# A change to a kernel

A Trainium2 kernel in raw Bass. Each change is traced through the code before it is run; then its result is given, and at the end why.

## The inputs

From the reference program:

~~~python
D_MODEL = 1024
BATCH = 1
SEQ = 512
DEPTH = 1
PLE_DIM = 256
D_FF = 2816
N_HEADS = 8
N_KV_HEADS = 2
HEAD_DIM = 64
HEADS_PER_GROUP = N_HEADS // N_KV_HEADS
NSA_WIDTH = N_HEADS * HEAD_DIM
KV_WIDTH = N_KV_HEADS * HEAD_DIM
S5_WIDTH = D_MODEL - NSA_WIDTH
S5_GROUP = 16
S5_GROUPS = S5_WIDTH // S5_GROUP
S5_STATE = 64
CMP_LEN = 32
CMP_STRIDE = 16
CMP_HIDDEN = 256
SEL_BLOCK = 64
SEL_TOPK = 16
WINDOW = 512
Q_BLOCK = 128
ROPE_THETA = 10000.0
RMS_EPS = 1e-6
NEG = -1e30
BIG = 1e9
IN_COLS = NSA_WIDTH + 6 * KV_WIDTH + 3 * N_HEADS + S5_WIDTH
DEPTH_2 = 2
D_RG = D_MODEL
RG_HEADS = 8
RG_HEAD_DIM = D_RG // RG_HEADS
D_ML = D_MODEL
ML_HEADS = 4
ML_HEAD_DIM = D_ML // ML_HEADS
D_MIX = D_RG + D_ML
D_IN = 2 * D_RG + 3 * D_ML
CONV_WIDTH = 4
RG_C = 8.0
ML_CHUNK = 128
EPS = 1e-6
_drawn_inputs = setup_inputs
def setup_inputs(seed=0):
    out = dict(first_inputs(seed))
    for name, value in second_inputs(seed + 1).items():
        if name != "x":
            out[name + "_2"] = value
    return out
def setup_inputs(seed=0):
    import zlib
    import numpy as np
    out = dict(_drawn_inputs(seed))
    spreads = {}
    factors = {'norm_ffn1': 2.755,
     'norm_mix': 3.773,
     'cmp_pe_k': 8.0,
     'cmp_pe_v': 3.057,
     's5_a_re': 64.0,
     's5_a_im': 2.874,
     's5_log_dt': 2.899,
     's5_b_re': 4.05,
     's5_b_im': 4.067,
     's5_c_re': 4.102,
     's5_c_im': 4.021,
     's5_b_glu': 8.0,
     'norm_ffn2': 3.112,
     'norm_ple': 6.803,
     'norm_g_2': 8.0,
     'rg_conv_b_2': 5.302,
     'rg_w_a_2': 2.871,
     'rg_b_a_2': 23.766,
     'rg_b_x_2': 8.0,
     'ml_conv_b_2': 8.0,
     'ml_w_if_2': 8.0,
     'ml_norm_g_2': 8.0,
     'final_g_2': 8.15}
    for name, (base, spread) in spreads.items():
        noise = np.random.default_rng([zlib.crc32(name.encode()), seed]).standard_normal(out[name].shape)
        drawn = base * np.exp(spread * noise) if base else spread * noise
        out[name] = jnp.asarray(drawn.astype(out[name].dtype))
    for name, factor in factors.items():
        out[name] = (out[name] * factor).astype(out[name].dtype)
    return out
~~~

## The kernel

This version passes the check below. Parts that the changes do not touch are left out, as marked.

~~~python
from contextlib import ExitStack
import numpy as np
import concourse.bass as bass
from concourse import mybir
ALU = mybir.AluOpType
ACT = mybir.ActivationFunctionType
F32 = mybir.dt.float32
F32R = mybir.dt.float32r
AXX = mybir.AxisListType.X
P = 128
T = 512
KD = 8
NEG = -1e30
EPS = 1e-6
# ... lines 15 to 20 left out
VEC_AT = {}
_n = 0
for _name, _w in VEC_COLS:
    VEC_AT[_name] = (_n, _w)
# ... lines 25 to 57 left out
        for part in (0, 2, 1):
# ... lines 59 to 65 left out
class Queue:
    def __init__(self, sem):
        self.sem, self.n, self.ops, self.seen = sem, 0, [], {}
    def wait(self, *tokens):
# ... lines 70 to 79 left out
    def __call__(self, fn, *tokens, sig=True):
        self.wait(*tokens)
# ... lines 82 to 88 left out
    def last(self):
        return (self.sem, self.n)
def program(nc, D, out):
    ctx = ExitStack()
    with ctx:
# ... lines 94 to 99 left out
        def sb(name, n, dt=F32):
            at[0] += (n + 7) // 8 * 8
            return place(name, at[0] - (n + 7) // 8 * 8, n, dt)
        def tiles_(t):
            return t[:, :].rearrange("p (k t) -> p k t", t=T)
        H = tiles_(sb("H", KD * T))
        at_hn = at[0]
        HNH, HNL = tiles_(sb("HNH", KD * T, F32R)), tiles_(sb("HNL", KD * T, F32R))
        HX = place("HX", at_hn, 2 * KD * T)
        TMPf = sb("TMP", 4 * T)
        TMP = tiles_(TMPf)
        SQf = sb("SQ", 2 * T)
        SQ = tiles_(SQf)
        ACC = sb("ACC", T)[:, :]
        RSf = sb("RS", 2 * T)
        RS, RR = RSf[:, 0:T], RSf[:, T:2 * T]
        CONST = sb("CONST", NCONST)
# ... lines 117 to 123 stand in the diff
        AR = sb("AR", NAR)
        NSLOT, SLOT = 3, 1408
        RAW = sb("RAW", NSLOT * SLOT)
        NW = 3
        WHI, WLO = sb("WHI", NW * SLOT, F32R), sb("WLO", NW * SLOT, F32R)
        assert base + 4 * at[0] <= 229344, at[0]
        HIDH, HIDL = tiles_(place("HIDH", at_ar + 7168, 11 * T, F32R)), tiles_(place("HIDL", at_ar + 7168 + 11 * T, 11 * T, F32R))
        YRH, YRL = tiles_(place("YRH", at_ar + 8224, 8 * T, F32R)), tiles_(place("YRL", at_ar, 8 * T, F32R))
        PS = [ctx.enter_context(nc.psum_tensor(f"PS{b}", [P, T], F32)) for b in range(8)]
        def const(name):
            a, w = CONST_AT[name]
            return CONST[:, a:a + w]
        def vec(name, i=None, n=1):
            a, w = VEC_AT[name]
            return VEC[:, a:a + w] if i is None else VEC[:, a + i:a + i + n]
        COS, SIN, IDENT, ONES, ROT = (const(n) for n in ("cos", "sin", "ident", "ones", "rot"))
# ... lines 140 to 143 left out
        slot_free = [[] for _ in range(NSLOT)]
        w_free = [[] for _ in range(NW)]
# ... lines 146 to 149 left out
        def fetch():
# ... lines 151 to 154 left out
            src = D[name] if i is None else D[name][i]
# ... lines 156 to 158 left out
            sp.ops.append(lambda e: e.dma_start(raw, src).then_inc(slot_sem[s], 16))
            tok = (slot_sem[s], 16 * (k // NSLOT + 1))
# ... lines 161 to 166 left out
            hi, lo = WHI[:, w * SLOT:w * SLOT + n], WLO[:, w * SLOT:w * SLOT + n]
            th = A(act, hi, raw, ACT.Copy, tok, w_free[w])
            tl = TT(dve, lo, raw, hi.bitcast(F32), ALU.subtract, th)
# ... lines 170 to 190 left out
        def chunk(name, i, shape):
            raw, s, tok = ask(name, i, False)
# ... lines 193 to 196 left out
        def wchunk(name, i, k, m=P):
            hi, lo, w, th, tl = ask(name, i, True)
            return shaped(hi, (k, m)), shaped(lo, (k, m)), w, th, tl
        def wrelease(w, *tokens):
            w_free[w] = list(tokens)
            ahead()
        own = [0]
        def load(dst, src, q=sp, *tokens):
            s = sem(f"s_ld{own[0]}")
            own[0] += 1
            q.wait(*tokens)
            q.ops.append(lambda e: e.dma_start(dst, src).then_inc(s, 16))
            return (s, 16)
        banks = [(b, []) for b in range(7)]
        STAT = PS[7]
        def take():
            b, tokens = banks.pop(0)
            pe.wait(*tokens)
            return b
        def give(b, *tokens):
            banks.append((b, list(tokens)))
        def mm(o, l, r, start=True, stop=True, *tokens, sig=False):
            return pe(lambda e: e.matmul(o, l, r, start=start, stop=stop, skip_group_check=True), *tokens, sig=sig)
        def tr(o, i, ident, *tokens, sig=False):
            return pe(lambda e: e.transpose(o, i, ident), *tokens, sig=sig)
        def dense(o, lhs, rhs, wtok, xtoks):
            n = len(lhs)
            t = None
            for k in range(n):
                t = mm(o, lhs[k], rhs[k], k == 0, k == n - 1, wtok if k == 0 else None, xtoks[k], sig=k == n - 1)
            return t
        def dense3(o, w, xh, xl, xt, off=0, n=None, start=True, stop=True):
            hi, lo, _, th, tl = w
# ... lines 230 to 236 left out
        def A(q, o, i, f, *tokens, **kw):
            return q(lambda e: e.activation(o, i, f, **kw), *tokens)
        def TT(q, o, a, b, op, *tokens):
            return q(lambda e: e.tensor_tensor(o, a, b, op), *tokens)
        def TS(q, o, a, s1, s2, op0, op1, *tokens):
            if op1 is None:
                return q(lambda e: e.tensor_scalar(o, a, s1, None, op0), *tokens)
            return q(lambda e: e.tensor_scalar(o, a, s1, s2, op0, op1), *tokens)
        def STT(o, a, s, b, op0, op1, *tokens):
            return dve(lambda e: e.scalar_tensor_tensor(out=o, in0=a, scalar=s, in1=b, op0=op0, op1=op1), *tokens)
        def RECIP(o, i, *tokens):
            return dve(lambda e: e.reciprocal(o, i), *tokens)
        def bc(ap, axis, shape):
            return ap.unsqueeze(axis).to_broadcast(shape)
        M_, A_, S_ = ALU.mult, ALU.add, ALU.subtract
        def everyone():
            return [pe.last, act.last, dve.last, pool.last]
        def ar(at, *shape):
            n = int(np.prod(shape))
            assert at + n <= NAR, (at, shape)
            v = AR[:, at:at + n]
            if len(shape) == 2:
                v = v.rearrange("p (a b) -> p a b", b=shape[1])
            if len(shape) == 3:
                v = v.rearrange("p (a b c) -> p a b c", b=shape[1], c=shape[2])
            return v
        t_vec = load(VEC[:, :], D["vecs"])
        t_xs = [load(H[:, 2 * c:2 * c + 2, :], D["xT"][:, 2 * c:2 * c + 2, :], act) for c in range(4)]
        t_const = load(CONST[:, :], D["consts"], act)
        HT = [t_xs[k // 2] for k in range(KD)]
        HNHk, HNLk = [HNH[:, k, :] for k in range(KD)], [HNL[:, k, :] for k in range(KD)]
        sq_free = [None, None]
        acc_free = [None]
        first = {}
        def square(k, acc, tok, scale=1.0):
            if k == 0:
                first[id(acc)] = A(act, acc, H[:, k, :], ACT.Square, tok, acc_free[0], scale=scale)
                return first[id(acc)]
# ... lines 275 to 280 stand in the diff
            return t
        def rstd(dst, src, n, *tokens):
            t = TS(dve, dst, src, 1.0 / n, EPS, M_, A_, *tokens)
# ... lines 284 to 304 stand in the diff
            l = STT(HNL[:, k, :], H[:, k, :], gain, HNH[:, k, :].bitcast(F32), M_, S_, h)
            return h, l
        def need_rs(*readers):
            if rs["acc"] is not None:
                t = colsum(ACC, rs["acc"])
                rs["acc"] = None
                rs["tok"], stat_free[0] = rstd(RS, STAT[:, :], 1024.0, t, *readers)
                acc_free[0] = t
            return rs["tok"]
        def next_norm(name, xt, free):
            def post(m):
                t = square(m, ACC, HT[m])
                xt[m] = split_x(m, vec(name, m), HT[m], free())
                if m == KD - 1:
                    rs["acc"] = t
            return post
        CB = ar(5120, 1024)
        ada_at = [0]
        ada_c = []
        def ada_start(t):
            t_c = load(CB, D["c"].partition_broadcast(P), act, t)
# ... lines 326 to 330 left out
        def ada():
# ... lines 332 to 335 left out
            pool.ops.append(lambda e: e.dma_start(w, D["w_ada"][c]).then_inc(ada_sem[c % 2], 16))
            t = dve(lambda e: e.tensor_tensor_reduce(
                out=w, in0=w, in1=CB, scale=1.0, scalar=0.0, op0=M_, op1=A_,
                accum_out=MOD[:, c:c + 1]), (ada_sem[c % 2], 16 * (c // 2 + 1)), ada_c)
            ada_free[c % 2] = [t]
        tmp_free = [[], [], [], []]
        HIDHk, HIDLk = [HIDH[:, k, :] for k in range(11)], [HIDL[:, k, :] for k in range(11)]
        def ffn(w13, w2, xt, post, pre=None, side=lambda half, i: None):
            hid_free = pre
            for half in range(2):
                hidt = []
                for mi in range(11):
                    bs = []
# ... lines 349 to 386 left out
        CpR, CpI = ar(6144, 16, 32), ar(6656, 16, 32)
# ... lines 388 to 394 left out
        def s5_params():
            dt, x, th, k, r, cs, sn, t1, t2, arr, aii, br, bi, den = (sm(i) for i in range(14))
# ... lines 397 to 464 left out
        def softplus_neg(dst, x):
            y, z, z2, acc, t1 = (LA[:, 16 * i:16 * i + 16] for i in range(5))
# ... lines 467 to 501 left out
        V_ = [[ar(at_v, 2, T) for at_v in pair] for pair in ((9216, 10240), (11264, 12288))]
# ... lines 503 to 505 left out
        CE = CEf.rearrange("p (a b c) -> p a b c", b=8, c=32)
        Q = ar(13312, 4, T)
        KC, KSL, KW, VCT = (AR[:, 15360 + T * i:15360 + T * (i + 1)] for i in range(4))
# ... lines 509 to 529 left out
        tiles = w_in_tiles()
# ... lines 531 to 542 left out
        def s5():
            temps = [SQ[:, 0, :], SQ[:, 1, :], RR, ACC]
            temp_free = [[sq_free[0], sq_free[1], acc_free[0]] for _ in range(4)]
            c_done = [None] * 2
            d_at = VEC_AT["s5_d"][0]
            def f4(x):
                return x.rearrange("p (c t) -> p c t", t=P)
            def tables(t16):
                return bc(TC[:, t16, :], 1, [P, 4, P]), bc(TSN[:, t16, :], 1, [P, 4, P])
            def drive(b, j):
                t16 = 2 * b + j
# ... lines 554 to 558 left out
                vr, vi = V_[b % 2][0][:, j, :], V_[b % 2][1][:, j, :]
                c4, s4 = tables(t16)
                k1, k2 = 2 * j, 2 * j + 1
                t1, t2 = temps[k1], temps[k2]
                d1 = TT(dve, f4(vr), f4(PS[bR][:, :]), c4, M_, tR, c_done[b % 2], t_s5, t_pre)
                d2 = TT(dve, f4(t1), f4(PS[bI][:, :]), s4, M_, tI, temp_free[k1])
                d3 = TT(dve, f4(vi), f4(PS[bI][:, :]), c4, M_)
                d4 = TT(dve, f4(t2), f4(PS[bR][:, :]), s4, M_, temp_free[k2])
                give(bR, d4)
                give(bI, d3)
                e1 = TT(pool, vr, vr, t1, A_, d1, d2)
                e2 = TT(pool, vi, vi, t2, S_, d3, d4)
                temp_free[k1], temp_free[k2] = [e1], [e2]
                return e1, e2
            def scan(b, c, vt, carry):
                cols = slice(P * c, P * c + P)
                for j in range(2):
                    rho = RHO[:, 2 * b + j:2 * b + j + 1].to_broadcast([P, P])
                    for z in range(2):
                        v = V_[b % 2][z][:, j, cols]
                        ini = 0.0 if c == 0 else E3[:, z, j:j + 1]
                        sc = dve(lambda e, v=v, rho=rho, ini=ini: e.tensor_tensor_scan(
                            out=v, data0=rho, data1=v, initial=ini, op0=M_, op1=A_), vt[j][z], carry)
                if c == 3:
                    return sc, None
                lr_, li_ = V_[b % 2][0][:, :, P * c + P - 1], V_[b % 2][1][:, :, P * c + P - 1]
                ce, se = TC[:, 2 * b:2 * b + 2, P - 1], TSN[:, 2 * b:2 * b + 2, P - 1]
                TT(dve, E1[:, 0, :], lr_, ce, M_, sc)
                TT(dve, E1[:, 1, :], lr_, se, M_)
                TT(dve, E2[:, 0, :], li_, se, M_)
                t = TT(dve, E2[:, 1, :], li_, ce, M_)
                TT(dve, E3[:, 0, :], E1[:, 0, :], E2[:, 0, :], S_, t)
                return sc, TT(dve, E3[:, 1, :], E1[:, 1, :], E2[:, 1, :], A_)
            def back(b, j, sc):
                vr, vi = V_[b % 2][0][:, j, :], V_[b % 2][1][:, j, :]
                c4, s4 = tables(2 * b + j)
# ... lines 595 to 631 stand in the diff
                    for j in range(2):
# ... lines 633 to 639 stand in the diff
        def s5_step(n=1):
            for _ in range(n):
                next(s5g, None)
        def rope(b, t, dst, scale, q):
            a = STT(TMP[:, q, :], PS[b][:, :], scale, RS, M_, M_, t, r, tmp_free[q])
            give(b, a)
            def rest():
                b2 = take()
                t2 = mm(PS[b2][:, :], ROT, TMP[:, q, :], True, True, a, t_const, sig=True)
                p1 = TT(pool, dst, TMP[:, q, :], COS, M_, a, t_pre)
                d = TT(dve, TMP[:, q, :], PS[b2][:, :], SIN, M_, t2, p1)
                give(b2, d)
                d2 = TT(pool, dst, dst, TMP[:, q, :], A_, d)
                tmp_free[q] = [d2]
                return d2
# ... lines 655 to 657 left out
        def pairs_of(z):
            src, tok = (KC, kt["kc"]) if z == 0 else (VCT, kt["vc"])
            lt = []
            for g in range(2):
                lt.append(load(XAp[0:64, g, :], src[64 * g:64 * g + 64, :], act, tok, xa[0], t_pre))
                lt.append(load(XAp[64:128, g, 0:T - 1], src[64 * g:64 * g + 64, 1:T], act))
# ... lines 664 to 671 left out
        def compress(z):
            bs = [take(), take()]
# ... lines 674 to 712 left out
        for i, (nm, dst) in enumerate(names):
# ... lines 714 to 729 left out
        bs = [take() for _ in range(4)]
        for z in range(2):
            hi, lo, wi, th, tl = wchunk("w_inV", z, 4, 280)
            for tt in range(4):
                o = PS[bs[tt]][:, 0:280]
                for k in range(4):
                    kk = 4 * z + k
# ... lines 737 to 752 left out
        def weigh():
# ... lines 754 to 773 left out
            for qt in range(4):
                t2 = TT(dve, CE[:, qt, :, 0:31], CE[:, qt, :, 0:31], bc(c01[:, qt, 0:31], 1, [P, 8, 31]), M_, t)
# ... lines 776 to 787 left out
        def scores(i, kind, qt):
            nk = P * (qt + 1)
            K_ = KSL if kind == 1 else KW
            bs = [take(), take()]
# ... lines 792 to 806 left out
            def scale():
# ... lines 808 to 875 left out
        tmp_free = [[x for y in pt_free for x in y] for _ in range(4)]
# ... lines 877 to 880 left out
        for m in range(4):
            w, s, wt = chunk("w_glu", m, (4, P))
            b = take()
            t = dense(PS[b][:, :], [w[:, k, :] for k in range(4)], [U[:, k, :] for k in range(4)], wt, ot[4:8])
            release(s, t)
            a = A(act, TMP[:, m, :], PS[b][:, :], ACT.Sigmoid, t, tmp_free[m], bias=vec("b_glu", m))
            give(b, a)
            sg.append(a)
        for m in range(4):
            ot[4 + m] = TT(dve, U[:, m, :], U[:, m, :], TMP[:, m, :], M_, sg[m], t)
            tmp_free[m] = [ot[4 + m]]
        att_done = everyone()
        xt = [None] * KD
        post = next_norm("norm_ffn2", xt, lambda: att_done)
        rhs = [Q[:, i, :] for i in range(4)] + [U[:, i, :] for i in range(4)]
        for m in range(KD):
            w, s, wt = chunk("w_out", m, (8, P))
            b = take()
            t = dense(PS[b][:, :], [w[:, k, :] for k in range(8)], rhs, wt, ot)
            release(s, t)
            HT[m] = TT(dve, H[:, m, :], PS[b][:, :], H[:, m, :], A_, t, HT[m])
            give(b, HT[m])
            post(m)
        xt_ple = [None] * KD
        WP = ar(0, 2, 1024)
        PT_ = ar(2048, 2, T)
        t_wp = load(AR[:, 0:2048], D["w_ple"], sp, att_done)
# ... lines 908 to 931 stand in the diff
            t = TS(dve, GS[:, 8 * l:8 * l + 8], MOD[:, 24 * l + 8:24 * l + 16], 1.0, None, A_, None, t)
# ... lines 933 to 964 stand in the diff
            XM = ar(4096, 8, 515)
            XR = ar(4096, 8, T)
            XC = ar(8224, 8, T)
# ... lines 968 to 983 stand in the diff
                for i in range(3):
                    t = STT(dst, x[:, i:i + T], cw(i), dst, M_, A_, t)
                return t
            RX, IX, CX = Q2, K2, XC
            XP = [AR[:, 1024 * z:1024 * z + 515] for z in range(2)]
            wax = ar(2048, 2, 8, P)
            t_wax = load(AR[:, 2048:4096], D["rg_w"][l], act, start)
            t_xp = [pool(lambda e, x=x: e.memset(x[:, 0:3], 0.0), start) for x in XP][-1]
            t_pad = pool(lambda e: e.memset(XM[:, :, 0:3], 0.0), start)
            xp_free = [[], []]
            rt, itk, ct, yt = [], [], [], []
            pend = []
            def gates(hh, c):
                for z, (dst, bn, lst) in enumerate(((RX, "rg_b_a", rt), (IX, "rg_b_x", itk))):
                    b = take()
                    t = mm(PS[b][:, :], wax[:, z, hh, :], CX[:, hh, :], True, True, c, t_wax, sig=True)
                    a = A(act, dst[:, hh, :], PS[b][:, :], ACT.Sigmoid, t, start, bias=vec(bn, 8 * l + hh))
# ... lines 1001 to 1008 stand in the diff
                d = conv(CX[:, hh, :], x, "rg", hh, a, start)
                xp_free[hh % 2] = [d]
                ct.append(d)
                pend.append((hh, d))
                if len(pend) > 1:
                    gates(*pend.pop(0))
            xmt = []
            ax = []
            for m in range(8):
                b, t = proj(2, m)
                if m == 0:
                    t_g = gates(*pend.pop(0))
                a = A(act, XM[:, m, 3:515], PS[b][:, :], ACT.Copy, t, t_pad, start)
                give(b, a)
                xmt.append(a)
                hh = m
                ca = CA[:, 8 * l + hh:8 * l + hh + 1]
                p1 = TT(pool, IX[:, hh, :], IX[:, hh, :], CX[:, hh, :], M_, itk[hh], ct[hh])
                q = hh % 4
                th = A(act, TMP[:, q, :], RX[:, hh, :], ACT.Tanh, rt[hh], t_ca, tmp_free[q], scale=ca)
                a = A(act, RX[:, hh, :], RX[:, hh, :], ACT.Exp, th, scale=ca)
                a2 = A(act, CX[:, hh, :], RX[:, hh, :], ACT.Square, a, p1, t_g)
                d = STT(CX[:, hh, :], CX[:, hh, :], 1.0, TMP[:, q, :], A_, M_, a2)
                tmp_free[q] = [d]
                ax.append((d, p1, a))
            hst = []
            for hh in range(8):
                d, p1, a = ax[hh]
                a2 = A(act, CX[:, hh, :], CX[:, hh, :], ACT.Sqrt, d, scale=-1.0)
# ... lines 1038 to 1056 left out
            qtk, ktk = [], []
            for z, (dst, lst) in enumerate(((Q2, qtk), (K2, ktk))):
                for c in range(2):
                    w, s, wt = chunk("ml_wqk", 4 * l + 2 * z + c, (4, 256))
                    for h in (2 * c, 2 * c + 1):
                        for mt in range(2):
                            m = 2 * h + mt
                            b = take()
                            t = dense(PS[b][:, :], [w[:, 2 * (h % 2) + kk, P * mt:P * mt + P] for kk in range(2)],
                                      [XC[:, 2 * h + kk, :] for kk in range(2)], wt, [xct[2 * h], xct[2 * h + 1]])
                            a = A(act, dst[:, m, :], PS[b][:, :], ACT.Copy, t, rg_done)
# ... lines 1068 to 1071 left out
            v2t = [[None, None] for _ in range(4)]
            for c in range(2):
                w, s, wt = chunk("ml_wv", 2 * l + c, (4, 256))
                for tt in range(4):
                    b = take()
                    for h in (2 * c, 2 * c + 1):
                        for kk in range(2):
                            t = mm(PS[b][:, 256 * (h % 2):256 * (h % 2) + 256], XM[:, 2 * h + kk, 3 + P * tt:3 + P * tt + P],
                                   w[:, 2 * (h % 2) + kk, :], kk == 0, kk == 1, wt, xmt[2 * h + kk], sig=kk == 1)
                    a = A(act, V2[:, tt, T * c:T * c + T], PS[b][:, :], ACT.Copy, t, t_qk)
                    give(b, a)
                    v2t[tt][c] = a
                release(s, t)
            b = take()
            for c in range(2):
                w, s, wt = chunk("ml_wvT", 2 * l + c, (4, 256))
                for h in (2 * c, 2 * c + 1):
# ... lines 1089 to 1120 stand in the diff
            d = A(act, ln_, PS[bf][:, :], ACT.Abs, tf, t_qkv)
            a = A(act, ln_, ln_, ACT.Exp, d, scale=-1.0)
            a = A(act, ln_, ln_, ACT.Ln, a, bias=1.0)
            d = STT(FE, PS[bf][:, :], 0.0, ln_, ALU.min, S_, a)
            give(bf, d)
            d = dve(lambda e: e.tensor_tensor_scan(out=FC, data0=FE, data1=ZR, initial=0.0, op0=A_, op1=A_), d, zt)
            te = TT(dve, EE, PS[bi][:, :], FC, S_, ti, d)
            give(bi, te)
            d = dve(lambda e: e.tensor_tensor_scan(out=MM, data0=EE, data1=ZR, initial=0.0, op0=ALU.max, op1=ALU.max), te)
            nmt = TS(dve, NM, MM, -1.0, None, M_, None, d)
            mt_ = TT(dve, MM, MM, FC, A_, nmt)
            b = take()
            for j in range(4):
                t = tr(PS[b][:, P * j:P * j + P], EE[:, P * j:P * j + P], IDENT, te, sig=j == 3)
            et = A(act, ET, PS[b][:, :].rearrange("p (j h x) -> p j h x", j=4, h=4)[:, :, :, 0], ACT.Copy, t, start)
            give(b, et)
            sqt = []
            def gated(h):
                ps = [TT(pool, Q2[:, m, :], Q2[:, m, :], OG[m], M_, ogt[m], cellt[m], t_cell) for m in (2 * h, 2 * h + 1)]
                ss = [A(act, OG[m], Q2[:, m, :], ACT.Square, p) for m, p in zip((2 * h, 2 * h + 1), ps)]
                sqt.append(TT(pool, OG[2 * h], OG[2 * h], OG[2 * h + 1], A_, *ss))
            WB = [XR[:, 0, :], XR[:, 1, :]]
            SBF = [XR[:, 6, :], XR[:, 7, :]]
            wb_free = [[nmt, ti, tf], [nmt]]
# ... lines 1145 to 1208 left out
            RH = XR
# ... lines 1210 to 1213 left out
            for m in range(8):
# ... lines 1215 to 1218 left out
                if m % 2 == 0:
                    h = m // 2
                    b = take()
                    ts = mm(PS[b][:, :], ONES, OG[m], True, True, sqt[h], sig=True)
                    r = TS(dve, RH[:, h, :], PS[b][:, :], 1.0 / 256, EPS, M_, A_, ts, cells_done)
                    give(b, r)
                    a = A(act, RH[:, h, :], RH[:, h, :], ACT.Sqrt, r)
                    r = RECIP(RH[:, h, :], RH[:, h, :], a)
                d2 = STT(Q2[:, m, :], Q2[:, m, :], vec("ml_norm_g", 8 * l + m), RH[:, h, :], M_, M_, r)
                normed.append(TT(dve, Q2[:, m, :], Q2[:, m, :], K2[:, m, :], M_, d2, d))
            proj_done = t
            tmp_free = [[ts] for _ in range(4)]
            sq_free[:] = [ts, ts]
            for m in range(8):
                hi = A(act, HNH[:, m, :], Q2[:, m, :], ACT.Copy, normed[m], proj_done)
                yp.append((hi, TT(dve, HNL[:, m, :], Q2[:, m, :], HNH[:, m, :].bitcast(F32), S_, hi)))
            yh = [YRH[:, k, :] for k in range(8)] + HNHk
            yl = [YRL[:, k, :] for k in range(8)] + HNLk
            bo = {}
            for m, c in out2_order():
                if c == 0:
                    bo[m] = take()
                b = bo[m]
                w = wchunk("w_out2", 16 * l + 2 * m + c, 8)
                t = dense3(PS[b][:, :], w, yh, yl, yp, 8 * c, 8, c == 0, c == 1)
                wrelease(w[2], t)
                if c == 0:
# ... lines 1246 to 1254 stand in the diff
        for c in range(4):
            sp.wait(HT[2 * c], HT[2 * c + 1])
            sp.ops.append(lambda e, c=c: e.dma_start(out[:, 2 * c:2 * c + 2, :], OUT[:, 2 * c:2 * c + 2, :]).then_inc(s_out, 16))
            nout += 16
        sp.ops.append(lambda e: e.wait_ge(s_out, nout))
        block = ctx.enter_context(nc.Block())
        def play(q):
            def run(e):
                for op in q.ops:
                    op(e)
# ... lines 1265 to 1270 left out
def _tiles(w, mc):
    k, m = w.shape
    return np.ascontiguousarray(w.reshape(k // P, P, m // mc, mc).transpose(2, 1, 0, 3).reshape(m // mc, P, -1))
def _cols(v):
    return v.reshape(-1, P).T
def _consts():
# ... lines 1277 to 1283 left out
    c["ident"] = np.eye(P)
    c["ones"] = np.ones((P, P))
    c["rot"] = np.eye(P)[np.arange(P) ^ 32]
    i = np.arange(P)
    c["causal"] = np.where(i[None, :] <= i[:, None], 0.0, NEG)
    tok = np.arange(4)[None, :, None] * P + i[:, None, None]
    end = np.arange(32)[None, None, :] * 16 + 31
    ok = (end <= tok) & (np.arange(32)[None, None, :] < 31)
    c["cneg"] = np.where(ok, 0.0, NEG).reshape(P, 128)
    c["c01"] = ok.astype(np.float32).reshape(P, 128)
# ... lines 1294 to 1300 stand in the diff
    f = np.float32
    A = {}
    A["xT"] = np.ascontiguousarray(I["x"][0].T.reshape(8, P, T).transpose(1, 0, 2))
    A["pT"] = np.ascontiguousarray(I["p"][0, 0].T.reshape(2, P, T).transpose(1, 0, 2))
    for z, n in (("a", "ffn1"), ("b", "ffn2")):
        w1, w3 = (_tiles(I[f"{n}_w{k}"][0], P) for k in (1, 3))
        A["w13" + z] = np.ascontiguousarray(np.stack([w1, w3], 1).reshape(44, P, 1024))
        w2 = I[f"{n}_w2"][0]
        A["w2" + z] = np.concatenate([_tiles(w2[1408 * k:1408 * k + 1408], P) for k in range(2)], 0)
    perm = np.concatenate([h * 64 + np.arange(64) for i in range(4) for h in (i, 4 + i)])
    heads = [h for i in range(4) for h in (i, 4 + i)]
    w = I["w_in"][0]
    part = lambda k: w[:, 512 + 128 * k:640 + 128 * k]
    A["w_inA"] = _tiles(np.concatenate([w[:, 1304:1816], part(0), part(1), part(2), part(4), w[:, perm]], 1), P)
    wg = w[:, 1280:1304].reshape(1024, 8, 3)[:, heads, :].transpose(0, 2, 1).reshape(1024, 24)
    wv = np.concatenate([part(3), part(5), wg], 1)
    A["w_inV"] = np.concatenate([_tiles(wv[512 * z:512 * z + 512], 280) for z in range(2)], 0)
    wk2 = I["cmp_wk2"][0]
    A["small_w"] = np.ascontiguousarray(np.concatenate(
        [_tiles(np.concatenate([wk2, wk2], 1), P)[0], _tiles(I["cmp_wv2"][0], 64)[0]], 1))
    for n in ("wk1", "wv1"):
        a = I["cmp_" + n][0]
        A[n] = np.concatenate([_tiles(a[512 * k:512 * k + 512], 256) for k in range(4)], 0)
    bc = np.zeros((P, 2048), f)
    for z, n in enumerate(("s5_b_re", "s5_b_im")):
        b = I[n][0]
# ... lines 1327 to 1329 left out
    for z, n in enumerate(("s5_c_re", "s5_c_im")):
        c = I[n][0]
# ... lines 1332 to 1336 left out
    A["w_glu"] = _tiles(I["s5_w_glu"][0], P)
    wo = I["w_out"][0]
    A["w_out"] = _tiles(np.concatenate([wo[:512][perm], wo[512:]], 0), P)
    A["w_pg"] = _tiles(I["w_ple_gate"][0], P)
    A["w_ple"] = _tiles(I["w_ple"][0], 1024)[0]
    A["c"] = np.ascontiguousarray(I["c_2"].reshape(1024))
    wa = np.concatenate([I["w_ada_2"][l].T.reshape(24, P, 1024) for l in range(2)], 0)
    A["w_ada"] = np.ascontiguousarray(wa)
    A["w_in2"] = np.concatenate([_tiles(I["w_in_2"][l], P) for l in range(2)], 0)
    A["rg_w"] = np.ascontiguousarray(np.stack([np.concatenate(
        [I[n][l].transpose(1, 0, 2).reshape(P, 1024) for n in ("rg_w_a_2", "rg_w_x_2")], 1) for l in range(2)]))
    def heads4(a):
        return a.reshape(2, 4, P, 256).transpose(0, 2, 1, 3).reshape(2, P, 1024)
# ... lines 1350 to 1356 stand in the diff
    conv = lambda a: np.concatenate([_cols(a[l, i]) for l in range(2) for i in range(4)], 1)
    bif = np.zeros((P, 2), f)
    bif[0:8, :] = I["ml_b_if_2"].T
    V = {
        "norm_ffn1": _cols(I["norm_ffn1"][0]), "norm_mix": _cols(I["norm_mix"][0]), "norm_ffn2": _cols(I["norm_ffn2"][0]),
        "norm_ple": _cols(I["norm_ple"][0]), "norm_final": _cols(I["norm_final"]),
        "a_re": _cols(I["s5_a_re"][0]), "a_im": _cols(I["s5_a_im"][0]), "log_dt": _cols(np.repeat(I["s5_log_dt"][0], 64)),
        "s5_d": _cols(I["s5_d"][0]), "b_glu": _cols(I["s5_b_glu"][0]), "pe_k": _cols(I["cmp_pe_k"][0]), "pe_v": _cols(I["cmp_pe_v"][0]),
        "norm_g": two(I["norm_g_2"]), "b_ada": two(I["b_ada_2"]),
        "rg_conv_w": conv(I["rg_conv_w_2"]), "rg_conv_b": two(I["rg_conv_b_2"]), "rg_b_a": two(I["rg_b_a_2"]), "rg_b_x": two(I["rg_b_x_2"]),
        "rg_lam": two(I["rg_lambda_2"]), "ml_conv_w": conv(I["ml_conv_w_2"]), "ml_conv_b": two(I["ml_conv_b_2"]),
        "ml_norm_g": two(I["ml_norm_g_2"]), "final_g": _cols(I["final_g_2"]), "b_if": bif,
    }
    A["vecs"] = np.ascontiguousarray(np.concatenate([V[n] for n, _ in VEC_COLS], 1))
    A["consts"] = _consts()
    return A
def kernel(**inputs):
    import concourse.bacc as bacc
    from concourse.bass_utils import run_bass_kernel_spmd
    I = {k: np.asarray(v) for k, v in inputs.items()}
    nc = bacc.Bacc("TRN2", target_bir_lowering=False, num_devices=1)
    arrays, D = {}, {}
    for name, a in _layout(I).items():
        arrays[f"in_{name}"] = a
        D[name] = nc.dram_tensor(f"in_{name}", a.shape, mybir.dt.from_np(a.dtype), kind="ExternalInput").ap()
    out = nc.dram_tensor("out_0", (P, 8, T), F32, kind="ExternalOutput").ap()
    program(nc, D, out)
# ... lines 1384 to 1386 left out
~~~

## The check

Each version is built for the chip and then run in the instruction-level simulator with its race detector on. The run must end, and the outputs must be finite and agree with the reference within bounds. A version can fail by a data race, a semaphore race, a deadlock, NaN or inf, wrong values, a read of memory that it has not written, or a refusal by the build. The simulator fills memory that was never written with NaN and refuses most reads of bytes that still belong to an earlier tile.

## Change 1, to the kernel above

~~~diff
--- before.py
+++ after.py
@@ -117,7 +117,7 @@
         VEC = sb("VEC", NVEC)
         MOD = sb("MOD", 48)
         GS = sb("GS", 40)
-        TOK = sb("TOK", 8)[:, :]
+        TOK = sb("TOK", 16)[:, :]
         LA = sb("LA", 6 * 16)
         NAR = 20800
         at_ar = at[0]
@@ -275,6 +275,8 @@
             t = A(act, SQ[:, k % 2, :], H[:, k, :], ACT.Square, tok, sq_free[k % 2], scale=scale)
             sq_free[k % 2] = TT(pool, acc, acc, SQ[:, k % 2, :], A_, t, first[id(acc)], pool.last)
             return sq_free[k % 2]
+        def square_last(tok):
+            return A(act, SQ[:, 1, :], H[:, KD - 1, :], ACT.Square, tok, sq_free[1])
         stat_free = [None]
         def colsum(acc, tok):
             t = mm(STAT[:, :], ONES, acc, True, True, tok, t_const, stat_free[0], sig=True)
@@ -284,21 +286,30 @@
             back = t
             t = A(act, dst, dst, ACT.Sqrt, t)
             return RECIP(dst, dst, t), back
-        def rstd_fast(dst, tokens_, n, ready, free, x=None):
+        def token_sums(b, at_, tiles, ready):
+            for j in range(4):
+                for i, a in enumerate(tiles):
+                    t = mm(PS[b][:, at_ + j:at_ + j + 1], a[:, P * j:P * j + P], ONES[:, 0:1], i == 0, i == len(tiles) - 1,
+                           ready[i], t_const, sig=j == 3)
+            return t
+        def token_rstd(dst, src, s, *tokens):
+            d = TS(dve, s, src, 1.0 / 1024, EPS, M_, A_, *tokens)
+            a = A(act, s, s, ACT.Sqrt, d)
+            return RECIP(dst, s, a)
+        def spread(dst, at_, tok, free):
             b = take()
             for j in range(4):
-                for i, a in enumerate(tokens_):
-                    t = mm(PS[b][:, j:j + 1], a[:, P * j:P * j + P], ONES[:, 0:1], i == 0, i == len(tokens_) - 1,
-                           ready[i], t_const, sig=j == 3)
-            s1, s2 = TOK[:, 0:4], TOK[:, 4:8]
-            d = TS(dve, s1, PS[b][:, 0:4], 1.0 / n, EPS, M_, A_, t)
-            a = A(act, s1, s1, ACT.Sqrt, d)
-            d2 = RECIP(s2, s1, a)
-            for j in range(4):
-                t2 = mm(PS[b][:, P * j:P * j + P], TOK[:, 4 + j:5 + j].to_broadcast([P, P]), IDENT, True, True, d2, sig=j == 3)
-            a = A(act, dst, PS[b][:, :], ACT.Copy, t2, free)
+                t = mm(PS[b][:, P * j:P * j + P], TOK[:, at_ + j:at_ + j + 1].to_broadcast([P, P]), IDENT, True, True, tok, sig=j == 3)
+            a = A(act, dst, PS[b][:, :], ACT.Copy, t, free)
             give(b, a)
-            return a, t
+            return a
+        def rstd_last(dst, ta, tl, free):
+            b = take()
+            t = token_sums(b, 0, [ACC, SQ[:, 1, :]], [ta, tl])
+            acc_free[0], sq_free[1] = t, t
+            d = token_rstd(TOK[:, 4:8], PS[b][:, 0:4], TOK[:, 0:4], t)
+            give(b, d)
+            return spread(dst, 4, d, free)
         rs = {"tok": None, "acc": None}
         def split_x(k, gain, tok, *free):
             h = A(act, HNH[:, k, :], H[:, k, :], ACT.Copy, tok, t_vec, *free, scale=gain)
@@ -595,37 +606,33 @@
                 k1, k2 = 2 * j, 2 * j + 1
                 t1, t2 = temps[k1], temps[k2]
                 d1 = TT(pool, f4(t1), f4(vr), s4, M_, sc, temp_free[k1])
-                d2 = TT(pool, f4(t2), f4(vi), s4, M_, temp_free[k2])
+                d2 = STT(f4(t2), f4(vi), -1.0, s4, M_, M_, sc, temp_free[k2])
                 d3 = TT(pool, f4(vr), f4(vr), c4, M_, d1)
                 d4 = TT(pool, f4(vi), f4(vi), c4, M_, d2)
-                def add():
-                    e1 = TT(dve, vr, vr, t2, S_, d3)
-                    e2 = TT(dve, vi, vi, t1, A_, d4)
-                    temp_free[k1], temp_free[k2] = [e2], [e1]
-                    return e1, e2
-                return add
+                return (CpR, t2, d2), (CpI, t1, d1), (CpR, vr, d3), (CpI, vi, d4)
             def read(b, done):
                 y4 = b // 2
                 rows = slice(64 * (b % 2), 64 * (b % 2) + 64)
                 bY = take()
-                for z, Cp in enumerate((CpR, CpI)):
+                for z in range(4):
                     for j in range(2):
                         t16 = 2 * b + j
                         r = 32 * (t16 % 4)
-                        tY = mm(PS[bY][r:r + 32, :], Cp[:, t16, :], V_[b % 2][z][:, j, :], z == 0, z == 1, done[j][z], sig=True)
+                        Cp, x, tok = done[j][z]
+                        tY = mm(PS[bY][r:r + 32, :], Cp[:, t16, :], x, z == 0, z == 3, tok, sig=True)
                 c_done[b % 2] = tY
+                for k in range(4):
+                    temp_free[k] = [tY]
                 ot[4 + y4] = STT(U[rows, y4, :], U[rows, y4, :], VEC[rows, d_at + y4:d_at + y4 + 1], PS[bY][rows, :], M_, A_, tY)
                 give(bY, ot[4 + y4])
-            vt, adds = {}, {}
+            vt, turned_ = {}, {}
             for b in range(-1, 9):
                 carry = sc = None
                 for c in range(4 if 0 <= b < 8 else 0):
                     sc, carry = scan(b, c, vt[b], carry)
                     yield
                 if b >= 1:
-                    done = [add() for add in adds.pop(b - 1)]
-                    yield
-                    read(b - 1, done)
+                    read(b - 1, turned_.pop(b - 1))
                     yield
                 if b + 1 < 8:
                     vt[b + 1] = []
@@ -633,7 +640,11 @@
                         vt[b + 1].append(drive(b + 1, j))
                         yield
                 if sc is not None:
-                    adds[b] = [back(b, j, sc) for j in range(2)]
+                    yield
+                    turned_[b] = []
+                    for j in range(2):
+                        turned_[b].append(back(b, j, sc))
+                        yield
             sq_free[0] = temp_free[0] + temp_free[1]
             sq_free[1] = acc_free[0] = sq_free[0] + temp_free[2] + temp_free[3]
         s5g = s5()
@@ -908,24 +919,37 @@
         t_p = load(PT_, D["pT"], sp)
         ffn("w13b", "w2b", xt, next_norm("norm_ple", xt_ple, lambda: x13[0]), pre=[t, att_done])
         ACC2 = ar(3072, T)
+        ple = {}
+        def ple_squares(m):
+            if m == 0:
+                t2 = A(act, ACC2, H[:, 0, :], ACT.Square, HT[0], scale=vec("norm_final", 0))
+                return square(0, ACC, HT[0]), t2
+            if m == KD - 1:
+                return square_last(HT[m]), A(act, TMP[:, 3, :], H[:, m, :], ACT.Square, tmp_free[3], scale=vec("norm_final", m))
+            q = 2 + m % 2
+            ta = square(m, ACC, HT[m])
+            t2 = A(act, TMP[:, q, :], H[:, m, :], ACT.Square, tmp_free[q], scale=vec("norm_final", m))
+            tmp_free[q] = [TT(pool, ACC2, ACC2, TMP[:, q, :], A_, t2, ple[0][1], pool.last)]
+            return ta, tmp_free[q][0]
         for m in range(KD):
             b2 = take()
             t2 = dense(PS[b2][:, :], [WP[:, k, P * m:P * m + P] for k in range(2)], [PT_[:, k, :] for k in range(2)], t_wp, [t_p] * 2)
             w = wchunk("w_pg", m, 8)
             b = take()
             t = dense3(PS[b][:, :], w, HNHk, HNLk, xt_ple)
-            wrelease(w[2], t)
             r = need_rs()
-            q = m % 4
+            q = m % 2
             d = TT(dve, TMP[:, q, :], PS[b][:, :], RS, M_, r, t, tmp_free[q])
             give(b, d)
             a = A(act, TMP[:, q, :], TMP[:, q, :], ACT.Sigmoid, d)
             d = TT(dve, TMP[:, q, :], PS[b2][:, :], TMP[:, q, :], M_, a, t2)
             give(b2, d)
+            if m:
+                ple[m - 1] = ple_squares(m - 1)
             HT[m] = TT(dve, H[:, m, :], H[:, m, :], TMP[:, q, :], A_, d, HT[m])
             tmp_free[q] = [HT[m]]
-            ta = square(m, ACC, HT[m])
-            tb = square(m, ACC2, HT[m], vec("norm_final", m))
+            wrelease(w[2], t)
+        ple[KD - 1] = ple_squares(KD - 1)
         ple_done = t
         t = TT(dve, MOD[:, :], MOD[:, :], vec("b_ada"), A_, dve.last)
         for l in range(2):
@@ -933,32 +957,39 @@
             t = TT(dve, GS[:, 8 * l:8 * l + 8], GS[:, 8 * l:8 * l + 8], vec("norm_g", 8 * l, 8), M_, t)
         GF = GS[:, 16:24]
         t_mod = TT(dve, GF, GS[:, 0:8], vec("norm_final"), M_, t)
-        r1, t1 = rstd_fast(RS, [ACC], 1024.0, [ta], ple_done)
-        t2 = colsum(ACC2, tb)
-        d = TT(dve, RR, STAT[:, :], RS, M_, t2, r1)
-        stat_free[0] = d
-        d = TT(dve, RR, RR, RS, M_, d)
-        d = TS(dve, RR, RR, 1.0 / 1024, EPS, M_, A_, d)
-        a = A(act, RR, RR, ACT.Sqrt, d)
-        d = RECIP(RR, RR, a)
-        t_rr = TT(dve, RR, RR, RS, M_, d)
-        acc_free[0] = [t1, t2]
+        b = take()
+        t1 = token_sums(b, 0, [ACC, SQ[:, 1, :]], [ple[6][0], ple[7][0]])
+        t2 = token_sums(b, 4, [ACC2, TMP[:, 3, :]], [ple[6][1], ple[7][1]])
+        acc_free[0], sq_free[1], tmp_free[3] = t1, t1, [t2]
+        R1, R2, S2 = TOK[:, 8:12], TOK[:, 12:16], TOK[:, 4:8]
+        r1 = token_rstd(R1, PS[b][:, 0:4], TOK[:, 0:4], t1)
+        d = TT(dve, S2, PS[b][:, 4:8], R1, M_, t2, r1)
+        give(b, d)
+        d = TT(dve, S2, S2, R1, M_, d)
+        d = token_rstd(R2, S2, S2, d)
+        d = TT(dve, R2, R2, R1, M_, d)
+        t_rr = spread(RR, 12, d, None)
+        t_rs = spread(RS, 8, r1, ple_done)
         for l in range(2):
             if l:
-                t_rr, acc_free[0] = rstd_fast(RR, [ACC], 1024.0, [ta], None)
+                t_rr = rstd_last(RR, ta, tl, None)
             hnt = []
-            for k in range(KD):
-                gain = GF[:, k:k + 1] if l == 0 else GS[:, 8 + k:9 + k]
-                shift = MOD[:, 24 * l + k:24 * l + k + 1]
-                q = k % 4
-                d = STT(TMP[:, q, :], H[:, k, :], gain, RR, M_, M_, t_rr, t_mod, HT[k], tmp_free[q])
-                h = A(act, HNH[:, k, :], TMP[:, q, :], ACT.Identity, d, ple_done, bias=shift)
-                d = STT(HNL[:, k, :], TMP[:, q, :], shift, HNH[:, k, :].bitcast(F32), A_, S_, h)
-                tmp_free[q] = [d]
-                hnt.append((h, d))
+            scaled_ = []
+            for k in range(KD + 1):
+                if k < KD:
+                    gain = GF[:, k:k + 1] if l == 0 else GS[:, 8 + k:9 + k]
+                    q = k % 4
+                    scaled_.append(STT(TMP[:, q, :], H[:, k, :], gain, RR, M_, M_, t_rr, t_mod, HT[k], tmp_free[q]))
+                if k:
+                    q = (k - 1) % 4
+                    shift = MOD[:, 24 * l + k - 1:24 * l + k]
+                    h = A(act, HNH[:, k - 1, :], TMP[:, q, :], ACT.Identity, scaled_[k - 1], ple_done, bias=shift)
+                    d = STT(HNL[:, k - 1, :], TMP[:, q, :], shift, HNH[:, k - 1, :].bitcast(F32), A_, S_, h)
+                    tmp_free[q] = [d]
+                    hnt.append((h, d))
             if l == 0:
                 for k in range(KD):
-                    HT[k] = STT(H[:, k, :], H[:, k, :], vec("norm_final", k), RS, M_, M_, hnt[k][1])
+                    HT[k] = STT(H[:, k, :], H[:, k, :], vec("norm_final", k), RS, M_, M_, hnt[k][1], t_rs)
             hn_done = dve.last
             start = everyone()
             Y = ar(0, 8, T)
@@ -968,16 +999,30 @@
             V2 = ar(8224, 4, 1024)
             Q2 = ar(12320, 8, T)
             K2 = ar(16416, 8, T)
-            WIF = ar(20512, 24, 8)
-            GV = ar(20704, 8, 8)
+            WIF = RSf[:, 0:768].rearrange("p (a b) -> p a b", b=32)
+            GV = RSf[:, 768:1024].rearrange("p (a b) -> p a b", b=32)
             ET = ar(20768, 4, 4)
-            t_wif = load(AR[:, 20512:20704], D["w_if"][l], act, start)
+            t_wif = load(RSf[:, 0:768], D["w_if"][l], pool, start)
             def proj(part, m):
                 w = wchunk("w_in2", 40 * l + 8 * part + m, 8)
                 b = take()
                 t = dense3(PS[b][:, :], w, HNHk, HNLk, hnt)
                 wrelease(w[2], t)
                 return b, t
+            def proj_pair(part, m):
+                ws = [wchunk("w_in2", 40 * l + 8 * part + m + i, 8) for i in range(2)]
+                bs = [take(), take()]
+                ts = []
+                for k in range(8):
+                    for (hi, lo, _, th, tl), b in zip(ws, bs):
+                        mm(PS[b][:, :], hi[:, k, :], HNHk[k], k == 0, False, th, hnt[k][0])
+                        mm(PS[b][:, :], lo[:, k, :], HNHk[k], False, False, tl)
+                for (hi, lo, w, th, tl), b in zip(ws, bs):
+                    for k in range(8):
+                        t = mm(PS[b][:, :], hi[:, k, :], HNLk[k], False, k == 7, hnt[k][1], sig=k == 7)
+                    wrelease(w, t)
+                    ts.append((b, t))
+                return ts
             def conv(dst, x, kind, m, *tokens):
                 cw = lambda i: vec(kind + "_conv_w", 32 * l + 8 * i + m)
                 t = TS(dve, dst, x[:, 3:3 + T], cw(3), vec(kind + "_conv_b", 8 * l + m), M_, A_, *tokens)
@@ -1001,8 +1046,9 @@
                     give(b, a)
                     lst.append(a)
                 return t
+            two_ = proj_pair(0, 0)
             for hh in range(8):
-                b, t = proj(0, hh)
+                b, t = two_[hh] if hh < 2 else proj(0, hh)
                 x = XP[hh % 2]
                 a = A(act, x[:, 3:515], PS[b][:, :], ACT.Copy, t, t_xp, xp_free[hh % 2], start)
                 give(b, a)
@@ -1089,32 +1135,34 @@
                     for mt in range(2):
                         m = 2 * h + mt
                         for kk in range(2):
-                            t = mm(PS[b][:, 8 * m:8 * m + 8], w[:, 2 * (h % 2) + kk, P * mt:P * mt + P], WIF[:, 16 + 2 * h + kk, :],
+                            t = mm(PS[b][:, 32 * m:32 * m + 32], w[:, 2 * (h % 2) + kk, P * mt:P * mt + P], WIF[:, 16 + 2 * h + kk, :],
                                    kk == 0, kk == 1, wt, t_wif, sig=kk == 1)
                 release(s, t)
-            gv = A(act, GV, PS[b][:, 0:64].rearrange("p (a b) -> p a b", b=8), ACT.Copy, t, start)
+            gv = A(act, GV, PS[b][:, 0:256].rearrange("p (a b) -> p a b", b=32), ACT.Copy, t, start)
             give(b, gv)
             b = take()
             lhs = [WIF[:, k, :] for k in range(16)] + [GV[:, k, :] for k in range(8)]
             rhs = [Q2[:, k, :] for k in range(8)] + [K2[:, k, :] for k in range(8)] + [XM[:, k, 3:515] for k in range(8)]
-            t = dense(PS[b][0:8, :], lhs, rhs, t_wif, qtk + ktk + [gv] + xmt[1:])
+            for k, tok in enumerate(qtk + ktk + [gv] + xmt[1:]):
+                o = PS[b][32 * (k % 4):32 * (k % 4) + 32, :]
+                t = mm(o, lhs[k], rhs[k], k < 4, k >= 20, t_wif, tok, sig=k >= 20)
             t_qkv = t
             OG = [TMP[:, 0, :], TMP[:, 1, :], SQ[:, 0, :], SQ[:, 1, :], RS, RR, TMP[:, 2, :], TMP[:, 3, :]]
-            og_free = [tmp_free[0], tmp_free[1], sq_free[0], sq_free[1], hn_done, hn_done]
+            og_free = [tmp_free[0], tmp_free[1], sq_free[0], sq_free[1], None, None]
             ogt = []
             def out_gate(m, *free):
                 b, t = proj(3, m)
                 a = A(act, OG[m], PS[b][:, :], ACT.Sigmoid, t, *free)
                 give(b, a)
                 ogt.append(a)
-            GB = XR[0:8, 0, :]
+            GB = XR[:, 0, :]
             FE, FC, EE, MM, NM, ZR = (XR[:, i, :] for i in range(1, 7))
             ln_ = XR[:, 7, :]
-            a = A(act, GB, PS[b][0:8, :], ACT.Identity, t, t_vec, bias=VEC[0:8, VEC_AT["b_if"][0] + l:VEC_AT["b_if"][0] + l + 1])
+            a = A(act, GB, PS[b][:, :], ACT.Identity, t, t_vec, bias=vec("b_if", l))
             give(b, a)
             bi, bf = take(), take()
-            ti = mm(PS[bi][:, :], const("sel_i")[0:8, :], GB, True, True, a, t_const, sig=True)
-            tf = mm(PS[bf][:, :], const("sel_f")[0:8, :], GB, True, True, sig=True)
+            ti = mm(PS[bi][:, :], const("sel_i"), GB, True, True, a, t_const, sig=True)
+            tf = mm(PS[bf][:, :], const("sel_f"), GB, True, True, sig=True)
             out_gate(0, og_free[0])
             out_gate(1, og_free[1])
             zt = pool(lambda e: e.memset(ZR, 0.0), t_qkv)
@@ -1246,9 +1294,12 @@
                     continue
                 HT[m] = STT(H[:, m, :], PS[b][:, :], MOD[:, 24 * l + 16 + m:24 * l + 17 + m], H[:, m, :], M_, A_, t, HT[m])
                 give(b, HT[m])
-                ta = square(m, ACC, HT[m])
+                if m < KD - 1:
+                    ta = square(m, ACC, HT[m])
+                else:
+                    tl = square_last(HT[m])
             ple_done = t
-        r1, _ = rstd_fast(RS, [ACC], 1024.0, [ta], None)
+        r1 = rstd_last(RS, ta, tl, None)
         OUT = ar(0, 8, T)
         HT = [STT(OUT[:, k, :], H[:, k, :], vec("final_g", k), RS, M_, M_, r1, everyone()) for k in range(KD)]
         nout = 0
@@ -1294,7 +1345,7 @@
     for z, n in enumerate(("sel_i", "sel_f")):
         s = np.zeros((P, P))
         for h in range(4):
-            s[4 * z + h, 32 * h] = 1.0
+            s[4 * z + h::32, 32 * h] = 1.0
         c[n] = s
     return np.ascontiguousarray(np.concatenate([c[n] for n, _ in CONST_COLS], 1).astype(np.float32))
 def _layout(I):
@@ -1350,7 +1401,9 @@
     A["ml_wqk"] = np.ascontiguousarray(np.concatenate([heads4(I[n][l]) for l in range(2) for n in ("ml_w_q_2", "ml_w_k_2")]))
     A["ml_wv"] = np.ascontiguousarray(np.concatenate([heads4(I["ml_w_v_2"][l]) for l in range(2)]))
     A["ml_wvT"] = np.ascontiguousarray(np.concatenate([heads4(I["ml_w_v_2"][l].transpose(0, 2, 1)) for l in range(2)]))
-    A["w_if"] = np.ascontiguousarray(np.stack([I["ml_w_if_2"][l].reshape(24, P, 8).transpose(1, 0, 2).reshape(P, 192) for l in range(2)]))
+    wif = np.zeros((2, P, 24, 32), f)
+    wif[:, :, :, 0:8] = np.stack([I["ml_w_if_2"][l].reshape(24, P, 8).transpose(1, 0, 2) for l in range(2)])
+    A["w_if"] = wif.reshape(2, P, 768)
     A["w_out2"] = np.concatenate([_tiles(I["w_out_2"][l], P).reshape(8, P, 2, 1024).transpose(0, 2, 1, 3).reshape(16, P, 1024)
                                   for l in range(2)], 0)
     two = lambda a: np.concatenate([_cols(a[l]) for l in range(2)], 1)
~~~

### Trace

1. The diff, in order:
   - `TOK` grows from 8 to 16 columns.
   - `square_last`, `token_sums`, `token_rstd`, `spread` and `rstd_last` replace `rstd_fast` (TOK, SQ[1], ACC, one taken bank at a time).
   - s5 `back`/`read`: four matmul terms replace two adds, temps are held until the read, and the yields change.
   - PLE: squares are delayed one trip, using TMP 2/3 and ACC2, and `wrelease` moves.
   - Two token sums go in one bank; RR and RS are spread.
   - The norm loop is skewed.
   - WIF/GV move into RSf, padded to 32 columns, loaded on Pool.
   - `proj_pair` is added for hh 0 and 1.
   - Gate matmuls go over four quadrants; GB has 128 rows; sel is replicated.
   - The layer end and final norm use `rstd_last`.

2. Space. `TOK` adds 8 floats, 32 bytes. CONST and VEC widths and `base` are left out, so no total can be formed, and the growth is small. WIF ends at 768 and GV at 1024, and RSf holds 2*512 = 1024. ET ends at 20784 of 20800.

3. s5 algebra. The old real part was vr·c − vi·s and the imaginary part vi·c + vr·s. Now t2 = −vi·s goes with CpR and t1 = vr·s with CpI; then vr·c goes with CpR and vi·c with CpI. z == 0 starts and z == 3 stops each 32-row quadrant once. The terms agree.

4. s5 temps. Is a temp overwritten before PE reads it? Trip b = 1: scan(1), then read(0) sets all four `temp_free` to tY, then drive(2) writes t1/t2 waiting on tY, then back(1) waits on e1/e2 from drive(2). Trip 0 has no read; back(0) waits on drive(1). Trip 8 only reads b = 7. V is guarded by `c_done[b % 2]`. In `back`, d3 overwrites vr after d1, and d4 overwrites vi after d2. All are ordered.

5. s5 steps. Old yields: 32 scan + 16 read + 16 drive = 64. New: 32 + 8 + 16 + 24 = 80. The calls of `s5_step` are in left-out lines, so whether they drain 80 cannot be shown.

6. PLE squares. m = 0 on trip 1 writes ACC2 and ACC; ACC waits on `acc_free[0]`, set by need_rs on trip 0. m = 5 uses SQ[1] and TMP[3]; m = 6 uses SQ[0] and TMP[2]; m = 7 writes SQ[1] after `sq_free[1]` and TMP[3] after `tmp_free[3]`. The second activation of m = 7 lacks HT[7], but the ACT queue already waited for it before the first. TMP 0/1 alternate under tmp_free. Each `HT[m-1]` is set a trip earlier.

7. The sums after PLE share one bank b:
   `t1 = token_sums(b, 0, ...)`, `t2 = token_sums(b, 4, ...)`, then `r1 = token_rstd(R1, PS[b][:, 0:4], TOK[0:4], t1)`.
   Within each sum, j is the outer loop, so a column's two matmuls finish before the next column's start flag clears the bank's bits. Values survive.

8. Who orders the VectorE read against the second sum? `token_rstd` gives its TS the token t1 only. PE, after the eighth matmul of the first sum, goes on to PS[b][:, 4:5]; its first matmul waits for ple[6][1], its second for ple[7][1], neither of them a VectorE read of b. No PE wait names r1 and no wait of the TS names t2. So the TS reads columns 0:4 of bank b, all 128 partitions, while eight matmuls write columns 4:8 of the same bank and partitions.

9. Do disjoint columns save it? The Trainium skill, page PSUM, says a TensorE write and a VectorE access in one bank and quadrant at once collide even at disjoint columns, and that the guard must go by bank, not by address. `take()` hands out one bank, so the second sum cannot be elsewhere. The old code placed the second sum in STAT, a separate bank, through `colsum(ACC2, tb)`. The later `TT(dve, S2, PS[b][:, 4:8], R1, M_, t2, r1)` waits on t2, too late for the first read.

10. Is the overlap real in time? ple[7][0] and ple[7][1] are adjacent 512-column ACT instructions. The first sum's remaining seven matmuls run between them, so the first matmul of the second sum follows t1 at once and the rest follow as soon as ple[7][1] lands. The TS starts after t1. The windows sit together.

11. Spreads. RS is rewritten with `ple_done`, a PE token, as free; the copy also waits on a PE product that waits on r1, a VectorE token later than every PLE read of RS. R2 in TOK[12:16] and R1 in TOK[8:12] are written before their spreads. Closed. `rstd_last` puts one sum in its bank, so its read has no such neighbour.

12. Skewed norm. At k = 4, TMP[0] is rewritten after `tmp_free[0]` set on trip k = 1. Last trip k = 8 handles only k − 1 = 7. H is rescaled after hnt and t_rs.

13. WIF in RSf. The Pool DMA waits on `start`, which holds dve.last after the RS and RR reads. OG[4] and OG[5] drop `hn_done`; their ACT writes wait on a proj matmul later in PE order than the WIF and GV reads, and PE waited on t_wif. Closed on the printed lines.

14. Gates. There are 8 + 8 + 1 + 7 = 24 tokens; k = 0..3 start the four quadrants and k = 20..23 stop them. `s[4z+h::32, 32h]` adds four rows; b_if is nonzero only in rows 0..7, so the bias counts once. Padded columns are written zero on the host, so GV is finite. GB is read after k = 23, and MATMULs complete in order.

15. `proj_pair` holds two of three W slots and two of seven banks; each weight gets hi·xh, lo·xh, hi·xl. The look-ahead is left out.

16. Forecast: the values look right. The fault is the unordered PE write and VectorE read in the bank shared by the two PLE token sums, present on every schedule as a missing edge, so a bank-level race report is expected. What remains open is whether the detector treats disjoint columns of a bank as a conflict, and the unseen s5 drain.

Verdict before the run: it fails with a data race (chance of passing: 30 in 100).

### Result

The version failed with a data race.

~~~text
PsumBankConflict: PSUM bank conflict (core 0): DVE READ(PS5) and the earlier PE WRITE(PS5) both use PSUM bank 5, partitions 0-31, and nothing orders them: the earlier instruction is PE instruction #4461 and engine DVE is only synchronized with PE instructions through #4453.
Prior Instruction I-12161 :  PE Matmult out=[dt.float32@PS5_set+7:[[512, 128], [1, 1]]] in=[dt.float32@CONST_57_set+1152:[[2048, 128], [1, 1]], dt.float32@TMP_53_set+1920:[[2048, 128], [1, 128]]] start_tensor_calc=False stop_tensor_calc=True tile_size=(128, 128) tile_position=(0, 0)  update:S[s_pe]++1
Current Instruction I-5113 : DVE TensorScalarPtr wait:S[s_pe]>=513 out=[dt.float32@TOK_61_set:[[16, 128], [1, 4]]] in=[dt.float32@PS5_set:[[512, 128], [1, 4]], 0.0009765625, 0.000001] op0=AluOpType.mult reverse0=False op1=AluOpType.add reverse1=False apply_transpose=False is_tensor_scalar_addr=False is_scalar_tensor_tensor=False is_tensor_tensor_scan=False negate_second_output=False  update:S[s_dve]++1
~~~

## Trying a fix

Steps 8 and 9 found this. PE #4461 is the eighth matmul of the second `token_sums`, writing column 7 (`PS5_set+7`); the DVE `TensorScalarPtr` reads columns 0:4 after `s_pe` 513, which covers PE only through #4453. The read must wait for `t2`, which counts both sums.

~~~diff
--- before.py
+++ after.py
@@ -963,5 +963,5 @@
         acc_free[0], sq_free[1], tmp_free[3] = t1, t1, [t2]
         R1, R2, S2 = TOK[:, 8:12], TOK[:, 12:16], TOK[:, 4:8]
-        r1 = token_rstd(R1, PS[b][:, 0:4], TOK[:, 0:4], t1)
+        r1 = token_rstd(R1, PS[b][:, 0:4], TOK[:, 0:4], t2)
         d = TT(dve, S2, PS[b][:, 4:8], R1, M_, t2, r1)
         give(b, d)
~~~

`t2` is a later token of the same PE queue, so waiting for it covers `t1` too and orders the read after all sixteen matmuls. The second sum waits on squares, not on `r1`, so no cycle arises. `give(b, d)` still follows the last read. The other printed sums have a bank to themselves. The remaining risk is a second fault hidden later: the `RSf` reuse, the padded gate matmuls, `proj_pair` with the left-out look-ahead, or numerical bounds. Chance of passing: 83 in 100.

The patched version passed the check.

The run confirms that waiting for `t2` closes the conflict and that no second fault was hidden behind it in the simulator; the patched version was not run on a chip. The patch cures the fault and gives up only the overlap of the first scaling with the second sum. A second bank from `take()` for that sum would keep the overlap, but no run tested that. The s5, `RSf`, gate and `proj_pair` hunks passed together; no run tested any of them alone.

## Why change 1 failed

The rule is the one on the Trainium skill's page PSUM: accesses by two engines are ordered by bank and quadrant, even for disjoint columns. Before the change, the bank taken in `rstd_fast` held one sum and `colsum` put the other in `STAT`, so a token for one sum was enough for its read. That page reports an error status, and mostly wrong data for the reader, when such accesses overlap, so a run on a chip could end with that error and wrong values if these two coincide.

The trace in hindsight. The forecast was right. Steps 7 to 9 decided it: one bank, `token_rstd` waiting on t1 alone, and the guard going by bank. Step 8's "No PE wait names r1" is true only up to the end of the second sum: the matmuls of `spread(RS, 8, r1, ple_done)` do wait for r1, as step 11 says, but they come too late to order the read against that sum. Step 10's "follows t1 at once" was a guess about timing, since that matmul also waits for ple[6][1], a Pool add; the missing edge does not need it. Step 16 left open whether disjoint columns of a bank count as a conflict, and the first run settles that they do. Step 5's count holds (80 yields, recounted 32 + 8 + 16 + 24), and it left the drain open because the `s5_step` calls are left out. The patched version keeps the s5 hunks and passed, so the check found no fault in the drain.

To carry over. When two matmul groups are moved into one PSUM bank and share a quadrant there, check that each VectorE or ScalarE access to either group waits for the last matmul of both, or that the later group's first matmul waits for the access, even where the columns are disjoint.
